# A change to a kernel

A Trainium2 kernel in raw Bass. Each change is traced through the code before it is run; then its result is given, and at the end why.

## The inputs

From the reference program:

~~~python
D_MODEL = 1024
BATCH = 1
SEQ = 1024
DEPTH = 2
N_MIXERS = 2
PLE_DIM = 256
EPS = 1e-6
NEG_BIG = -1e30
A_HEADS = 16
A_KV_HEADS = 4
A_GROUP = A_HEADS // A_KV_HEADS
A_HEAD_DIM = D_MODEL // A_HEADS
A_WIDTH = A_HEADS * A_HEAD_DIM
A_KV_WIDTH = A_KV_HEADS * A_HEAD_DIM
A_IN = A_WIDTH + 2 * A_KV_WIDTH + A_WIDTH
WINDOW = 128
BLOCK = 128
B_HEADS = 16
B_NOPE = 64
B_ROPE = 32
B_VDIM = 64
B_WIDTH = B_HEADS * B_VDIM
Q_LORA = 384
KV_LORA = 256
B_IN = Q_LORA + KV_LORA + B_ROPE + B_WIDTH
ROPE_THETA = 10000.0
Q_BLOCK = 128
N_A = (DEPTH + 1) // 2
N_B = DEPTH // 2
DEPTH_2 = 1
SSM_HEADDIM = 64
SSM_HEADS = 16
SSM_INNER = SSM_HEADS * SSM_HEADDIM
SSM_GROUPS = 2
SSM_HPG = SSM_HEADS // SSM_GROUPS
SSM_STATE = 64
CONV_K = 4
CHUNK = 128
CONV_DIM = SSM_INNER + 2 * SSM_GROUPS * SSM_STATE
ATT_HEADS = 8
ATT_HEADDIM = 128
ATT_INNER = ATT_HEADS * ATT_HEADDIM
N_BRANCHES = 2
IN_COLS = int(sum(IN_SPLITS))
_drawn_inputs = setup_inputs
def setup_inputs(seed=0):
    out = dict(first_inputs(seed))
    for name, value in second_inputs(seed + 1).items():
        if name != "x":
            out[name + "_2"] = value
    return out
def setup_inputs(seed=0):
    import zlib
    import numpy as np
    out = dict(_drawn_inputs(seed))
    spreads = {}
    factors = {'norm_g': 4.57,
     'a_sink': 45.376,
     'b_q_norm': 8.0,
     'b_kv_norm': 8.0,
     'ple_norm_g': 4.572,
     'b_ada_2': 7.773,
     'norm_w_2': 4.378,
     'conv_b_2': 25.476,
     'd_skip_2': 38.096,
     'ssm_norm_w_2': 6.324,
     'b_gate_2': 31.485}
    for name, (base, spread) in spreads.items():
        noise = np.random.default_rng([zlib.crc32(name.encode()), seed]).standard_normal(out[name].shape)
        drawn = base * np.exp(spread * noise) if base else spread * noise
        out[name] = __import__('jax').numpy.asarray(drawn.astype(out[name].dtype))
    for name, factor in factors.items():
        out[name] = (out[name] * factor).astype(out[name].dtype)
    return out
~~~

## The kernel

This version passes the check below. Parts that the changes do not touch are left out, as marked.

~~~python
from contextlib import ExitStack
import concourse.bass as bass
from concourse import mybir
F32 = mybir.dt.float32
F32R = mybir.dt.float32r
ALU = mybir.AluOpType
ACT = mybir.ActivationFunctionType
AX = mybir.AxisListType.X
P = 128
T = 1024
H = 512
EPS = 1e-6
# ... lines 13 to 103 left out
        self.at, self.sems, self.count, self.owner, self.last, self.seen = {}, {}, {}, {}, {}, {}
# ... lines 105 to 109 left out
    def up(self, e, name, *key, by=1):
        what = name[2:] if name[:2] in ("a ", "b ", "c ") else name.split("/")[0]
        s = self.sem(what)
        assert self.owner.setdefault(what, id(e)) == id(e), name
        self.count[what] += by
        assert (name, *key) not in self.at, (name, *key)
        self.at[(name, *key)] = (what, self.count[what])
        self.last[id(e)] = (what, self.count[what])
        return s, by
    def landed(self, e, name, *key):
        return self.up(e, name, *key, by=16)
    def wait_ge(self, e, *event):
        if self.table is None:
            return
        name, value = self.table[event]
        if self.seen.get((id(e), name), 0) < value:
            self.seen[id(e), name] = value
            e.wait_ge(self.sem(name), value)
# ... lines 128 to 134 left out
        self.at[key] = self.last[id(e)]
def program(nc, io, table):
    xT, pT, wflat, wada, vecs, rows, cst, abias, tabs, out = io
    stack = ExitStack()
    with stack:
        on = Flow(nc, stack, table)
        pe, dv, ac, po, sp = nc.tensor, nc.vector, nc.scalar, nc.gpsimd, nc.sync
# ... lines 142 to 146 left out
        BLK = {}
# ... lines 148 to 152 left out
        def at(off, shape, dt=F32):
            names[0] += 1
            return nc.alloc_sbuf_tensor_at(f"t{names[0]}", shape, dt, offset=off)
# ... lines 156 to 163 left out
        def region(off):
            c = [off]
            def f(shape, dt=F32):
                c[0] += size(shape)
                assert c[0] <= 229344, c[0] - 229344
                return at(c[0] - size(shape), shape, dt)
            return f
        def half(hf):
            return slice(hf * H, hf * H + H)
        ps = stack.enter_context(nc.psum_tensor("ps", [P, 8, H], F32))
# ... lines 174 to 180 left out
        ident, tri = csb[:, 0, :], csb[:, 1, :]
        idr = sb([P, P], F32R)
        mnr = sb([P, P], F32R)
        ones = sb([P, P])
# ... lines 185 to 190 left out
        ada = sb([P, 24])
# ... lines 192 to 194 left out
        OO = UO + 65536
# ... lines 196 to 211 left out
        freed = [[] for _ in range(8)]
        turn = {}
        def next_bank(*bs):
            turn[bs] = turn.get(bs, -1) + 1
            return bs[turn[bs] % len(bs)]
        def wait_bank(b):
            for event in freed[b]:
                on.wait_ge(pe, *event)
        def low(i):
# ... lines 221 to 235 left out
        def w_lo(e, i):
            if i < NW and e is (dv if low(i) == "wlo_dv" else po):
                n = block_width(PLAN[i])
                on.wait_ge(e, "whi", i)
                e.tensor_tensor(wlo[i % 2][:, 0:n], raw[i % 2][:, 0:n], whi[i % 2][:, 0:n], ALU.subtract) \
                    .then_inc(*on.up(e, low(i), i))
# ... lines 242 to 245 left out
        def mm(o, l, r, start, stop):
            return pe.matmul(o, l, r, start=start, stop=stop)
# ... lines 248 to 251 left out
        def lin(i, hf, b, hi, lo, need, frees, mid=None):
            nk, m, wh, wl = block(i)
            on.wait_ge(pe, "whi", i)
            on.wait_ge(pe, low(i), i)
# ... lines 256 to 265 left out
        def total(st, hf, b, acc, *need):
# ... lines 267 to 269 left out
            mm(ps[:, b, :], ones[:, :], acc[:, half(hf)], True, True).then_inc(*on.up(pe, "sums/tot", st, hf))
            freed[b] = [("ln", st, hf)]
        def rstd(st, hf, b, acc, n):
            on.wait_ge(ac, "sums/tot", st, hf)
            ac.activation(acc[:, half(hf)], ps[:, b, :], ACT.Ln, bias=eps[:, 0:1], scale=1.0 / n).then_inc(*on.up(ac, "ln", st, hf))
            on.wait_ge(ac, "ln", st, hf)
            ac.activation(acc[:, half(hf)], acc[:, half(hf)], ACT.Exp, scale=-0.5).then_inc(*on.up(ac, "rstd", st, hf))
# ... lines 277 to 283 left out
        bank = {}
        mneg = tmp[0][:, 0:P]
        def setup():
# ... lines 287 to 289 left out
            sp.dma_start(row[:, :], rows[:, 576:592]).then_inc(*on.landed(sp, "cst", 3))
# ... lines 291 to 318 left out
        def stage_a():
            V, Z = BLK["av"], BLK["az"]
# ... lines 321 to 325 left out
            def tensor():
                for k in range(8):
                    for j in range(2):
                        nk, m, wh, wl = block(V[j])
                        on.wait_ge(pe, "whi", V[j])
                        on.wait_ge(pe, low(V[j]), V[j])
# ... lines 332 to 356 left out
            def scalar():
# ... lines 358 to 372 left out
                for n in range(8):
                    for hf in range(2):
                        if hf:
                            w_hi(Z[n] + 2)
                        for q in turns[2 * hf:2 * hf + 2] if n == 0 else ():
# ... lines 378 to 380 left out
                            ac.activation(to, src, ACT.Copy).then_inc(*on.up(ac, "vh", *q))
# ... lines 382 to 386 left out
            def vector():
# ... lines 388 to 407 left out
                for n in range(8):
                    for hf in range(2):
                        for q in turns[2 * hf:2 * hf + 2] if n == 0 else ():
                            on.wait_ge(dv, "vh", *q)
                            hi, to, src = turned(q)
                            dv.tensor_tensor(to, src, hi, ALU.subtract).then_inc(*on.up(dv, "vl", *q))
                        on.wait_ge(dv, "mm", Z[n], hf)
                        to, before = T_z[n, hf]
                        on.wait_ge(dv, *before)
                        dv.tensor_tensor(to, ps[:, bank[Z[n], hf], :], RA[:, half(hf)], ALU.mult).then_inc(*on.up(dv, "zs", "A", n, hf))
                    for c in range(6):
                        to = adacc[:, c * H:(c + 1) * H]
                        on.wait_ge(dv, f"ada{c}", n)
# ... lines 421 to 429 left out
            def sync():
                for i in V:
                    w_load(i + 4)
                for n in range(8):
                    w_load(Z[n] + 4)
                    for k in (0, 1) if n == 0 else (n + 1,):
                        for c in range(6) if k < 8 else ():
# ... lines 437 to 440 left out
                            sp.dma_start(adr[c][:, :], wada[k * P:(k + 1) * P, c * H:(c + 1) * H]).then_inc(*on.landed(sp, f"ada{c}", k))
# ... lines 442 to 452 left out
        def stage_attn_a():
# ... lines 454 to 485 left out
            def ada_sums():
# ... lines 487 to 492 left out
                t.then_inc(*on.up(pe, "sums/ada"))
# ... lines 494 to 538 left out
            def scalar():
                def exps(i):
# ... lines 541 to 546 left out
                    ac.activation(M[:, 12:16], M[:, 12:16], ACT.Exp).then_inc(*on.up(ac, "a exp sink", i))
                def pt_hi(i):
                    for j in range(around(i)[1]):
# ... lines 550 to 553 left out
                        ac.activation(PTh[:, j, :, :], src, ACT.Copy).then_inc(*on.up(ac, "a pT_hi", i, j))
                def project(g):
                    for hf, src, ready in k_pieces(g):
                        if g % 2 == 0:
# ... lines 558 to 562 left out
                            ac.activation(kq2[64 * hf:64 * hf + 64, :], kq[64:128, :], ACT.Copy).then_inc(*on.up(ac, "k2", g, hf))
                        for x in range(2):
# ... lines 565 to 567 left out
                            ac.activation(Kh[64 * x:64 * x + 64, half(hf)], src, ACT.Copy).then_inc(*on.up(ac, "kqh", "k", g, hf, x))
                    for n in range(2):
                        for hf in range(2):
# ... lines 571 to 575 left out
                            for w in range(2):
                                ac.activation(QQ[0:64, 2 * n + w, half(hf)], kq[64 * w:64 * w + 64, :], ACT.Copy).then_inc(*on.up(ac, "kqh", "q", g, n, hf, w))
                for i in range(NA + 3):
                    if i % 8 == 0 and i < NA:
                        project(i // 8)
                        if i == 0:
                            on.wait_ge(ac, "ada", 2)
# ... lines 583 to 593 left out
            def vector():
# ... lines 595 to 629 left out
                def ada_out():
                    on.wait_ge(dv, "sums/ada")
                    dv.tensor_tensor(ada[:, :], ps[:, bank["ada"], 0:24], vec[:, VOFF["bada"]:VOFF["bada"] + 24], ALU.add).then_inc(*on.up(dv, "ada"))
                    on.wait_ge(dv, "ada")
                    dv.scalar_tensor_tensor(gsc[:, :], ada[:, 8:16], 1.0, vec[:, VOFF["nw2"]:VOFF["nw2"] + 8], ALU.add, ALU.mult) \
                        .then_inc(*on.up(dv, "ada", 1))
                    on.wait_ge(dv, "ada", 1)
                    dv.tensor_tensor(gsc[:, :], gsc[:, :], vec[:, VOFF["fng"]:VOFF["fng"] + 8], ALU.mult).then_inc(*on.up(dv, "ada", 2))
# ... lines 638 to 670 left out
                def pt_lo(i):
                    for j in range(around(i)[1]):
                        on.wait_ge(dv, "a pT_hi", i, j)
                        src = ps[:, (6, 0, 1)[j], :].rearrange("p (r q) -> p r q", r=4)
                        dv.tensor_tensor(PTl[:, j, :, :], src, PTh[:, j, :, :], ALU.subtract).then_inc(*on.up(dv, "a pT_lo", i, j))
                for i in range(NA + 3):
                    if i % 8 == 0 and i < NA:
                        project(i // 8)
                        if i == 0:
                            ada_out()
                            on.wait_ge(dv, "ada", 2)
# ... lines 682 to 698 left out
            def gpsimd():
# ... lines 700 to 705 left out
                for i in range(NA + 3):
                    if i % 8 == 0 and i < NA:
# ... lines 708 to 710 left out
                        if i == 0:
                            on.wait_ge(po, "ada", 2)
# ... lines 713 to 731 left out
            def og_hi(k, hf):
                on.wait_ge(ac, "U free", "pe")
                on.wait_ge(ac, "a og", 8 * (k // 2) + 4 * hf + 3, 1)
                ac.activation(Uh[:, k, half(hf)], OG[:, k, half(hf)], ACT.Copy).then_inc(*on.up(ac, "uh", "O", k, hf))
            def og_lo(e, k, hf):
                name = low_of(og_order, k, hf)
                if e is (dv if name == "ul" else po):
                    on.wait_ge(e, "uh", "O", k, hf)
                    e.tensor_tensor(Ul[:, k, half(hf)], OG[:, k, half(hf)], Uh[:, k, half(hf)], ALU.subtract).then_inc(*on.up(e, name, "O", k, hf))
# ... lines 741 to 809 left out
        def stage_ple(j, st, nxt):
# ... lines 811 to 814 left out
            steps, rows_done, had = [], [], set()
# ... lines 816 to 844 left out
            def vector():
                on.wait_ge(dv, "p_hi", j, 0)
                dv.tensor_tensor(Pl[:, 0, :], praw[0][:, :], Ph[:, 0, :], ALU.subtract).then_inc(*on.up(dv, "p_lo", j, 0))
# ... lines 848 to 897 left out
            def scalar():
                for k in range(2):
                    on.wait_ge(ac, f"p{k}", j)
                    ac.activation(Ph[:, k, :], praw[k][:, :], ACT.Copy).then_inc(*on.up(ac, "p_hi", j, k))
# ... lines 902 to 914 left out
            def gpsimd():
                on.wait_ge(po, "p_hi", j, 1)
                po.tensor_tensor(Pl[:, 1, :], praw[1][:, :], Ph[:, 1, :], ALU.subtract).then_inc(*on.up(po, "p_lo_po", j, 1))
# ... lines 918 to 970 left out
        def rope_gpsimd(ta, tb, hi, lo, key):
# ... lines 972 to 977 left out
            po.tensor_tensor(lo, ta[64:96], hi, ALU.subtract).then_inc(*on.up(po, "roped", *key, 2))
            on.settled(po)
        def stage_b():
            LQ, LK, LR, Z = BLK["bq"], BLK["bkv"], BLK["brope"][0], BLK["bz"]
# ... lines 982 to 990 left out
            every = tuple(range(8))
# ... lines 992 to 1041 left out
            def normed(w, C, T_, gain):
                name = "c" + w
                for hf in range(2):
                    for k in range(last[w] + 1):
# ... lines 1046 to 1050 left out
                        if k < 2:
                            on.wait_ge(dv, name + "_hi", k, hf)
                            dv.tensor_tensor(C[1][:, k, half(hf)], to, C[0][:, k, half(hf)], ALU.subtract).then_inc(*on.up(dv, name + "_lo", k, hf))
            def normed_hi(w, C, T_):
                name = "c" + w
                for hf in range(2):
                    rstd(w, hf, bank[w, hf], acc_of[w], dim[w])
                    for k in range(last[w] + 1):
                        on.wait_ge(ac, name, k, hf)
                        ac.activation(C[0][:, k, half(hf)], T_[k, hf][0], ACT.Copy).then_inc(*on.up(ac, name + "_hi", k, hf))
# ... lines 1061 to 1090 left out
            def gpsimd():
# ... lines 1092 to 1095 left out
                for hf in range(2):
                    on.wait_ge(po, "cq_hi", 2, hf)
                    po.tensor_tensor(CQ[1][:, 2, half(hf)], T_q[2, hf][0], CQ[0][:, 2, half(hf)], ALU.subtract).then_inc(*on.up(po, "cq_lo_po", 2, hf))
# ... lines 1099 to 1123 left out
        def stage_attn_b():
# ... lines 1125 to 1214 left out
            def scalar():
# ... lines 1216 to 1219 left out
                for i in range(NI + 4):
                    if 3 <= i < NI + 3:
                        for c in range(2):
# ... lines 1223 to 1226 left out
                            ac.activation(to, src, ACT.Copy).then_inc(*on.up(ac, "b pT_hi", i - 3, c))
                    if 1 <= i < NI + 1:
# ... lines 1229 to 1234 left out
                        ac.activation(Pm[u][:, :], o, ACT.Exp, bias=bm[:, c0:c0 + 1], accum_out=bm[:, c0 + 1:c0 + 2]).then_inc(*on.up(ac, "b exp", i - 1))
                    if i >= 5 and i % 2:
# ... lines 1237 to 1241 left out
                        ac.activation(t[vr, 0:256], ps[64:128, 6, 0:256], ACT.Copy).then_inc(*on.up(ac, "b out_lo", p))
# ... lines 1243 to 1250 left out
            def pair_ac(r, s):
                if s < 2:
# ... lines 1253 to 1257 left out
                    ac.activation(vb[s][:, :], ps[:, bank[HV[r], s], :], ACT.Copy).then_inc(*on.up(ac, "vb", r, s))
                else:
# ... lines 1260 to 1263 left out
                    ac.activation(to, src, ACT.Copy).then_inc(*on.up(ac, "b v_hi", r, s - 2))
# ... lines 1265 to 1271 left out
            def head_ac(h, s):
                hf = s % 2
                if s < 2:
# ... lines 1275 to 1279 left out
                    ac.activation(Qs[h % 2][0][0:64, half(hf)], ps[0:64, bank[HQ[h], hf], :], ACT.Copy, scale=B_SCALE).then_inc(*on.up(ac, "q_hi", h, hf))
                else:
# ... lines 1282 to 1287 left out
                    ac.activation(Ks[h % 2][0][0:64, half(hf)], src, ACT.Copy).then_inc(*on.up(ac, "k_hi", h, hf))
                    if h % 2 == 0:
                        if h:
                            on.wait_ge(ac, "k_lo", h - 1, hf)
                        ac.activation(RA[64 * hf:64 * hf + 64, 0:H], ps[64:128, bank[HK[h // 2], hf], :], ACT.Copy).then_inc(*on.up(ac, "b k2", h, hf))
            def vector():
# ... lines 1294 to 1298 left out
                for i in range(NI + 4):
                    if 3 <= i < NI + 3:
                        for c in range(2):
                            on.wait_ge(dv, "b pT_hi", i - 3, c)
                            to, src = turned(i - 3, c, 1)
                            dv.tensor_tensor(to, src, turned(i - 3, c, 0)[0], ALU.subtract).then_inc(*on.up(dv, "b pT_lo", i - 3, c))
# ... lines 1305 to 1331 left out
            def pair_dv(r, s):
                if s >= 2:
                    to, src = v_turned(r, s - 2, 1)
                    on.wait_ge(dv, "b v_hi", r, s - 2)
                    dv.tensor_tensor(to, src, v_turned(r, s - 2, 0)[0], ALU.subtract).then_inc(*on.up(dv, "b v_lo", r, s - 2))
            def head_dv(h, s):
# ... lines 1338 to 1344 left out
                else:
                    src, _ = k_source(h, hf)
                    on.wait_ge(dv, "k_hi", h, hf)
                    dv.tensor_tensor(Ks[h % 2][1][0:64, half(hf)], src, Ks[h % 2][0][0:64, half(hf)], ALU.subtract).then_inc(*on.up(dv, "k_lo", h, hf))
# ... lines 1349 to 1395 left out
        def stage_split_b():
# ... lines 1397 to 1400 left out
            for k, hf in order:
                ready(ac, k, hf)
                ac.activation(Uh[:, k, half(hf)], OG[:, k, half(hf)], ACT.Copy).then_inc(*on.up(ac, "uh", "P", k, hf))
            for e in (dv, po):
                after(e, "end attn B")
                for k, hf in order:
                    name = low_of(order, k, hf)
                    if e is (dv if name == "ul" else po):
                        on.wait_ge(e, "uh", "P", k, hf)
                        e.tensor_tensor(Ul[:, k, half(hf)], OG[:, k, half(hf)], Uh[:, k, half(hf)], ALU.subtract).then_inc(*on.up(e, name, "P", k, hf))
# ... lines 1411 to 1419 left out
        X = region(OO)
        XS = X([P, 8, T])
        BT, CT = X([P, T]), X([P, T])
        XDT = X([P, 8, H])
        BK = X([P, 8, P])
        CB = X([P, 8, P])
        PS = X([P, 8, H])
        MLO = OO + 32768 + 8192 + 16384 + 4096 + 4096 + 16384
        ML = [X([P, T]) for _ in range(2)]
        CP = [X([P, T]), at(YO + 61440, [P, T])]
# ... lines 1430 to 1439 stand in the diff
            rows_ = [(k, hf) for hf in range(2) for k in range(8)]
            T_ = tmps([((k, hf), ("ul", "C", k, hf)) for k, hf in rows_])
            for hf in range(2):
                for st, acc in (("D", RB), ("C", RC)):
                    b = bank[st, hf] = next_bank(*every)
                    total(st, hf, b, acc, ("acc", st, 7, hf))
                    freed[b] = [("norm/both", hf)]
            def vector():
                for hf in range(2):
                    rb, rc = RB[:, half(hf)], RC[:, half(hf)]
                    on.wait_ge(dv, "sums/tot", "C", hf)
# ... lines 1451 to 1462 left out
                for k in range(8):
                    for hf in range(2):
                        h = hT[:, k, half(hf)]
                        on.wait_ge(dv, "rstd", "D", hf)
                        dv.scalar_tensor_tensor(h, h, v("fng", k), RB[:, half(hf)], ALU.mult, ALU.mult).then_inc(*on.up(dv, "x2 out", k, hf))
            def low_part(k, hf):
                on.wait_ge(dv, "uh", "C", k, hf)
                dv.scalar_tensor_tensor(Ul[:, k, half(hf)], T_[k, hf][0], ada[:, k:k + 1], Uh[:, k, half(hf)], ALU.add, ALU.subtract) \
                    .then_inc(*on.up(dv, "ul", "C", k, hf))
            def scalar():
                for hf in range(2):
                    on.wait_ge(ac, "norm/both", hf)
                    ac.activation(RC[:, half(hf)], RC[:, half(hf)], ACT.Ln, bias=eps[:, 1:2], scale=1.0 / T).then_inc(*on.up(ac, "ln", "C", hf))
# ... lines 1476 to 1481 stand in the diff
                    ac.activation(Uh[:, k, half(hf)], T_[k, hf][0], ACT.Identity, bias=ada[:, k:k + 1]).then_inc(*on.up(ac, "uh", "C", k, hf))
                for hf in range(2):
                    ac.activation(RB[:, half(hf)], RB[:, half(hf)], ACT.Ln, bias=eps[:, 0:1], scale=1.0 / (T * EPS)).then_inc(*on.up(ac, "ln", "D", hf))
                for hf in range(2):
                    on.wait_ge(ac, "ln", "D", hf)
                    ac.activation(RB[:, half(hf)], RB[:, half(hf)], ACT.Exp, scale=-0.5).then_inc(*on.up(ac, "rstd", "D", hf))
            def sync():
                for k in range(8):
                    on.wait_ge(sp, "x2 out", k, 1)
                    sp.dma_start(x2d[k], hT[:, k, :]).then_inc(*on.landed(sp, "x2d", k))
            vector()
            scalar()
# ... lines 1494 to 1500 stand in the diff
            XB, DTF = BLK["xbc"], BLK["dtf"][0]
            T_d = tmps([(hf, ("sums/dt T", 0)) for hf in range(2)])
            def dst(n):
                return XS[:, n, :] if n < 8 else (BT, CT)[n - 8][:, :]
            def tensor():
                for q, n in enumerate(X_ORDER):
# ... lines 1507 to 1510 left out
                    for hf in range(2):
                        bank[XB[q], hf] = lin(XB[q], hf, next_bank(*every), Uh, Ul, need_c, [("conv in", q, hf)])
            def step_sizes():
                for hf in range(2):
                    bank[DTF, hf] = lin(DTF, hf, next_bank(*every), Uh, Ul, need_c, [("dt", hf)])
                b = bank["dt"] = next_bank(*every)
                wait_bank(b)
                for hf in range(2):
                    on.wait_ge(pe, "dt", hf)
                    for c in range(4):
                        t = pe.transpose(ps[:, b, (4 * hf + c) * 24:(4 * hf + c + 1) * 24], T_d[hf][0][0:24, c * P:(c + 1) * P], ident[0:24, 0:24])
                t.then_inc(*on.up(pe, "sums/dt T", 0))
                freed[b] = [("steps/soft", 0)]
            def cumsums():
# ... lines 1525 to 1536 stand in the diff
                        softplus()
                    if n == 4:
                        sums()
                    w = VOFF["cw"] + 4 * n
                    for hf in range(2):
                        to, x = dst(n)[:, half(hf)], xin[n % 2]
# ... lines 1543 to 1546 left out
                        on.wait_ge(dv, "steps/xin zero")
# ... lines 1548 to 1552 left out
            def softplus():
                n = [0]
                def done(ins):
                    ins.then_inc(*on.up(dv, "steps/soft", n[0]))
                    on.wait_ge(dv, "steps/soft", n[0])
                    n[0] += 1
                S, E, D, Q = s_[:, :], e_[:, :], d_[:, :], q_[:, :]
                on.wait_ge(dv, "sums/dt T", 0)
                on.wait_ge(dv, "rw")
                done(dv.tensor_tensor(S, ps[:, bank["dt"], 0:192], rw[:, 0:192], ALU.add))
                done(dv.tensor_tensor(S, S, rw[:, 192:384], ALU.mult))
                done(dv.tensor_scalar(E, S, -1.0, None, ALU.mult))
                done(dv.tensor_tensor(E, E, S, ALU.min))
                on.wait_ge(dv, "steps_exp/soft", 0)
                done(dv.tensor_scalar(D, E, 2.0, None, ALU.add))
                done(dv.reciprocal(D, D))
                done(dv.tensor_tensor(E, E, D, ALU.mult))
                done(dv.tensor_tensor(D, E, E, ALU.mult))
                done(dv.tensor_scalar(Q, D, 1.0 / 17, None, ALU.mult))
                for m in (15, 13, 11, 9, 7, 5, 3):
                    done(dv.scalar_tensor_tensor(Q, Q, 1.0 / m, D, ALU.add, ALU.mult))
                done(dv.scalar_tensor_tensor(Q, Q, 1.0, E, ALU.add, ALU.mult))
# ... lines 1575 to 1581 stand in the diff
                dv.tensor_copy(tot[:, :], ps[:, bank["cum"], 192:384]).then_inc(*on.up(dv, "steps/cum out", 1))
                on.wait_ge(dv, "steps/cum out", 1)
                dv.tensor_tensor(dec[:, :, :], tv[:, :, 0:16], nv[:, :, 0:16], ALU.add).then_inc(*on.up(dv, "steps/cum dec"))
                dv.memset(noff[:, 0, :], 0.0).then_inc(*on.up(dv, "steps/noff", 0))
# ... lines 1586 to 1591 stand in the diff
                        for hf in range(2):
                            if hf:
                                w_hi(DTF + 2)
                            to, before = T_d[hf]
                            on.wait_ge(ac, "mm", DTF, hf)
                            on.wait_ge(ac, *before)
                            ac.activation(to[0:24], ps[0:24, bank[DTF, hf], :], ACT.Copy).then_inc(*on.up(ac, "dt", hf))
# ... lines 1599 to 1606 stand in the diff
                        ac.activation(dec[:, :, :], dec[:, :, :], ACT.Exp).then_inc(*on.up(ac, "steps_exp/cum", 1))
                    for hf in range(2):
                        if hf:
                            w_hi(XB[q] + 2)
                        on.wait_ge(ac, "mm", XB[q], hf)
                        earlier = [p for p in range(q) if X_ORDER[p] % 2 == n % 2]
                        if earlier:
                            on.wait_ge(ac, "conv", earlier[-1], 1, 3)
                        ac.activation(xin[n % 2][:, 3 + hf * H:3 + hf * H + H], ps[:, bank[XB[q], hf], :], ACT.Copy).then_inc(*on.up(ac, "conv in", q, hf))
# ... lines 1616 to 1623 left out
            def sync():
                for q, n in enumerate(X_ORDER):
                    if n == 2:
                        on.wait_ge(sp, "ul", "C", 7, 1)
                        on.wait_ge(sp, "x2 out", 7, 1)
                        sp.dma_start(rw[:, :], rows[:, 0:576]).then_inc(*on.landed(sp, "rw"))
# ... lines 1630 to 1637 left out
        def stage_ssd():
# ... lines 1639 to 1654 left out
            T_ = tmps(users)
            sbank = {}
            def everything_in(e):
                on.wait_ge(e, "xb", X_ORDER[-1], 1)
                on.wait_ge(e, "steps_exp/cum", 1)
# ... lines 1660 to 1666 stand in the diff
                    on.wait_ge(pe, "xb", 8, 1)
                    transpose4(ps[:, b, :], BT[:, half(c2)]).then_inc(*on.up(pe, "ssd_T/b", c2))
                    freed[b] = [("bk", c2)]
                for g in range(2):
                    rg = slice(64 * g, 64 * g + 64)
                    for c2 in range(2):
                        b = sbank["cb", g, c2] = next_bank(2, 3)
                        wait_bank(b)
                        on.wait_ge(pe, "xb", 9, 1)
                        for c in range(4):
                            cc = slice((4 * c2 + c) * P, (4 * c2 + c + 1) * P)
                            t = mm(ps[:, b, c * P:(c + 1) * P], BT[rg, cc], CT[rg, cc], True, True)
                        t.then_inc(*on.up(pe, "cb", g, c2))
                        freed[b] = [("cb out", g, c2)]
                    segments(8 * g)
                    for c in range(8):
                        b = sbank["xdt", g, c] = next_bank(0, 1, 2, 3, 6, 7)
# ... lines 1684 to 1686 left out
                        for j in range(4):
                            t = pe.transpose(ps[:, b, j * P:(j + 1) * P], XS[:, 4 * g + j, c * P:(c + 1) * P], ident)
                        t.then_inc(*on.up(pe, "ssd_T/x", g, c))
                        freed[b] = [("xdt", g, c)]
                    gate_pe(4 * g, 0)
                    for c in range(7):
                        b = sbank["states", g, c] = next_bank(0, 1, 2, 3)
# ... lines 1694 to 1697 left out
                        freed[b] = [("state", g, c, 1)]
# ... lines 1699 to 1706 left out
                            gate_pe(t, hf)
                on.ends(pe, "end ssd", "pe")
            def gate_pe(t, hf):
                bank[ZS[t], hf] = lin(ZS[t], hf, next_bank(6, 7), Uh, Ul, need_c, [("zs_silu", "C", t, hf)])
            def segments(h):
# ... lines 1712 to 1721 stand in the diff
                rg = slice(64 * g, 64 * g + 64)
                cols = slice(P * (t % 4), P * (t % 4) + P)
                on.wait_ge(pe, "state", g, 6, 1)
                for hf in range(2):
                    wait_bank(hf)
                    for c in range(4):
                        cc = 4 * hf + c
                        x = mm(ps[:, hf, c * P:(c + 1) * P], PS[rg, cc, cols], CT[rg, cc * P:(cc + 1) * P], True, True)
                    x.then_inc(*on.up(pe, "y earlier", t, hf))
                    freed[hf] = [("y decayed", t, hf)]
            def own_chunk(h):
# ... lines 1733 to 1735 left out
                for hf in range(2):
                    b = 2 + hf
                    wait_bank(b)
                    for c in range(4):
                        cc = 4 * hf + c
                        x = mm(ps[vr, b, c * P:(c + 1) * P], XDT[:, cc, 64 * r:64 * r + 64], ML[h % 2][:, cc * P:(cc + 1) * P], True, True)
                    x.then_inc(*on.up(pe, "y", h, hf))
                    freed[b] = [("y own", h // 2, hf)] if h % 2 else []
            def vector():
                everything_in(dv)
                for g in range(2):
                    for c2 in range(2):
                        on.wait_ge(dv, "cb", g, c2)
                        src = ps[:, sbank["cb", g, c2], :].rearrange("p (c n) -> p c n", c=4)
                        dv.tensor_tensor(CB[:, 4 * c2:4 * c2 + 4, :], src, tri.unsqueeze(1).to_broadcast([P, 4, P]), ALU.mult) \
                            .then_inc(*on.up(dv, "cb out", g, c2))
                    weigh_dv(8 * g)
                    for c in range(8):
# ... lines 1754 to 1757 left out
                        dv.tensor_tensor(XDT[:, c, :].rearrange("p (h n) -> p h n", h=8), src, spv[:, c, 8 * g:8 * g + 8].unsqueeze(2).to_broadcast([P, 8, 64]), ALU.mult) \
# ... lines 1759 to 1761 left out
                    for c in range(7):
                        nx = PS[rg, c + 1, :]
                        on.wait_ge(dv, "state", g, c - 1, 1)
                        dv.tensor_tensor(nx.rearrange("p (h n) -> p h n", h=8), PS[rg, c, :].rearrange("p (h n) -> p h n", h=8),
                                         etot[rg, c, 8 * g:8 * g + 8].unsqueeze(2).to_broadcast([64, 8, 64]), ALU.mult).then_inc(*on.up(dv, "state", g, c, 0))
# ... lines 1767 to 1780 left out
            def pair_out(t):
                for hf in range(2):
                    y, E = XS[:, t, half(hf)], CP[t % 2][:, half(hf)]
                    on.wait_ge(dv, "y earlier", t, hf)
                    on.wait_ge(dv, "decay in", 2 * t + 1, hf)
# ... lines 1786 to 1804 left out
            def weigh_dv(h):
                g, M = h // 8, ML[h % 2]
                for hf in range(2):
                    on.wait_ge(dv, "seg", h, hf)
                    if h >= 2:
                        on.wait_ge(dv, "y", h - 2, 1)
                    for c in range(4):
                        cc = 4 * hf + c
# ... lines 1813 to 1817 left out
            def scalar():
                everything_in(ac)
                for c2 in range(2):
                    on.wait_ge(ac, "ssd_T/b", c2)
                    ac.activation(BK[:, 4 * c2:4 * c2 + 4, :].rearrange("p c n -> p (c n)"), ps[:, sbank["bk", c2], :], ACT.Copy).then_inc(*on.up(ac, "bk", c2))
# ... lines 1823 to 1850 left out
            def weigh_ac(h):
                M, E, vr = ML[h % 2], CP[h // 2 % 2], slice(64 * (h % 2), 64 * (h % 2) + 64)
                for hf in range(2):
                    on.wait_ge(ac, "segs", h, hf)
                    ac.activation(M[:, half(hf)], M[:, half(hf)], ACT.Exp).then_inc(*on.up(ac, "l exp", h, hf))
                    if h >= 4:
                        on.wait_ge(ac, "y out", h // 2 - 2, hf)
                    ac.activation(E[vr, half(hf)], ps[vr, 4 + hf, :], ACT.Exp).then_inc(*on.up(ac, "decay in", h, hf))
            def gpsimd():
                everything_in(po)
                for g in range(2):
                    for c in range(7):
# ... lines 1863 to 1865 left out
                        po.tensor_tensor(to.rearrange("p (h n) -> p h n", h=8), XDT[:, c, :].rearrange("p (h n) -> p h n", h=8),
                                         dec[:, c, 8 * g:8 * g + 8].unsqueeze(2).to_broadcast([P, 8, 64]), ALU.mult).then_inc(*on.up(po, "xd", g, c))
# ... lines 1868 to 1954 left out
        Y = region(YO)
# ... lines 1956 to 1959 left out
        Pf = [Y([P, T])] + [at(TMPO + 4096 * i, [P, T]) for i in range(2)]
# ... lines 1961 to 1963 left out
        def stage_attn_c():
# ... lines 1965 to 1976 left out
            def tensor():
                for n in range(8):
                    for hf in range(2):
                        bank[FZ[n], hf] = lin(FZ[n], hf, next_bank(0, 1, 2, 3), Uh, Ul, need_c, [("z", "C", n, hf)])
                for s in range(8):
                    head(0, s, next_bank(4, 5, 6, 7))
# ... lines 1983 to 2002 left out
            def head(h, s, b):
                if parts[s]:
                    W, hf = parts[s]
                    frees = {id(FQ): [("fq_lo", h, hf)], id(FK): [("fk_lo", h, hf)], id(FV): [("vf", h, hf)]}[id(W)]
                    bank[W[h], hf] = lin(W[h], hf, b, Uh, Ul, need_c, frees)
                else:
# ... lines 2009 to 2018 stand in the diff
                s, w = h % 2, i % 2
                nk, qs = width(i), slice(b * P, b * P + P)
                for x in [2 * w] if b < 4 else [2 * w, 2 * w + 1]:
                    wait_bank(x)
                    freed[x] = [("c max", i)]
# ... lines 2024 to 2029 left out
            def turn_p(i):
                b, w = i % 8, i % 3
                for x in [4] if b < 4 else [4, 5]:
                    wait_bank(x)
                    freed[x] = [("c pT_hi", i), ("c pT_lo", i)]
                on.wait_ge(pe, "c probs_dv", i)
                for j in range(b + 1):
                    t = pe.transpose(ps[:, 4 + j // 4, (j % 4) * P:(j % 4 + 1) * P], Pf[w][:, j * P:(j + 1) * P], ident)
                t.then_inc(*on.up(pe, "c pT", i))
            def turn_v(h, c):
# ... lines 2040 to 2042 left out
                freed[5] = [("c v_hi", h, c), ("c v_lo", h, c)]
            def values(p):
# ... lines 2045 to 2054 left out
                freed[6] = [("c og", p)]
            def scalar():
# ... lines 2057 to 2064 left out
                for i in range(NF + 4):
                    if 3 <= i < NF + 3:
# ... lines 2067 to 2070 left out
                        ac.activation(to, src, ACT.Copy).then_inc(*on.up(ac, "c pT_hi", i - 3))
                    if 1 <= i < NF + 1:
                        nk, S, c0 = width(i - 1), Pf[(i - 1) % 3], 4 * ((i - 1) % 4)
                        on.wait_ge(ac, "c shift", i - 1)
                        ac.activation(S[:, 0:nk], S[:, 0:nk], ACT.Exp, bias=fm[:, c0 + 1:c0 + 2], accum_out=fm[:, c0 + 2:c0 + 3]) \
                            .then_inc(*on.up(ac, "c exp", i - 1))
                    if i < NF and i % 8 in (3, 4):
# ... lines 2078 to 2081 left out
                        ac.activation(Vfh[:, 4 * c:4 * c + 4, :], ps[:, 5, :].rearrange("p (a m) -> p a m", a=4), ACT.Copy).then_inc(*on.up(ac, "c v_hi", h, c))
# ... lines 2083 to 2093 left out
            def head_ac(h, s):
                if parts[s]:
# ... lines 2096 to 2100 left out
                    if W is FV:
                        if h:
                            on.wait_ge(ac, "c vT", h - 1, 1)
                        ac.activation(Vf[:, half(hf)], src, ACT.Copy).then_inc(*on.up(ac, "vf", h, hf))
# ... lines 2105 to 2107 left out
                    if W is FQ:
                        ac.activation(Qf[h % 2][0][:, half(hf)], src, ACT.Copy, scale=C_SCALE).then_inc(*on.up(ac, "fq_hi", h, hf))
                    else:
                        ac.activation(Kf[h % 2][0][:, half(hf)], src, ACT.Copy).then_inc(*on.up(ac, "fk_hi", h, hf))
                else:
                    hf = s - 6
                    on.wait_ge(ac, "sums/f", h, hf)
                    if h >= 2:
                        on.wait_ge(ac, "c max", 8 * (h - 2) + 7)
                    for c in range(4):
                        cc = 4 * hf + c
# ... lines 2119 to 2121 left out
            def vector():
# ... lines 2123 to 2126 left out
                for i in range(NF + 4):
# ... lines 2128 to 2134 left out
                    if 3 <= i < NF + 3:
                        on.wait_ge(dv, "c pT_hi", i - 3)
                        to, src = turned(i - 3, PFl)
                        dv.tensor_tensor(to, src, turned(i - 3, PFh)[0], ALU.subtract).then_inc(*on.up(dv, "c pT_lo", i - 3))
# ... lines 2139 to 2195 left out
        def stage_merge():
# ... lines 2197 to 2224 left out
            def scalar():
                for k, hf in order:
                    on.wait_ge(ac, "c og", 4 * k + 2 * hf + 1)
                    ac.activation(OS[0][:, k, half(hf)], OG[:, k, half(hf)], ACT.Copy).then_inc(*on.up(ac, "uh", "A2", k, hf))
# ... lines 2229 to 2244 left out
            def merged_hi(k, hf):
                on.wait_ge(ac, "U free C", "pe")
                on.wait_ge(ac, "merged", k, hf)
                ac.activation(Uh[:, k, half(hf)], OG[:, k, half(hf)], ACT.Copy).then_inc(*on.up(ac, "uh", "M", k, hf))
            def merged_lo(e, k, hf):
                name = low_of(order_m, k, hf)
                if e is (dv if name == "ul" else po):
                    on.wait_ge(e, "uh", "M", k, hf)
                    e.tensor_tensor(Ul[:, k, half(hf)], OG[:, k, half(hf)], Uh[:, k, half(hf)], ALU.subtract).then_inc(*on.up(e, name, "M", k, hf))
            def split_lo(e):
                for k, hf in order:
                    name = low_of(order, k, hf)
                    if e is (dv if name == "ul" else po):
                        on.wait_ge(e, "uh", "A2", k, hf)
                        e.tensor_tensor(OS[1][:, k, half(hf)], OG[:, k, half(hf)], OS[0][:, k, half(hf)], ALU.subtract).then_inc(*on.up(e, name, "A2", k, hf))
# ... lines 2260 to 2309 left out
        def stage_end():
# ... lines 2311 to 2321 left out
            def vector():
                after(dv, "end merge", of=("pe", "ac", "po"))
                for n in range(8):
                    for hf in range(2):
# ... lines 2326 to 2328 left out
                        dv.scalar_tensor_tensor(y, ps[:, bank[CO[n], hf], :], ada[:, 16 + n:17 + n], y, ALU.mult, ALU.add).then_inc(*on.up(dv, "res", n, hf))
# ... lines 2330 to 2377 left out
def build(nc, xT, pT, wflat, wada, vecs, rows, cst, abias, tabs, out):
    aps = (xT, pT, wflat, wada, vecs, rows, cst, abias, tabs)
    draft = type(nc)("TRN2", target_bir_lowering=False, num_devices=1)
    io = [draft.dram_tensor(f"in_{n}", a.shape, F32, kind="ExternalInput").ap() for n, a in enumerate(aps)]
    io.append(draft.dram_tensor("out0", out.shape, F32, kind="ExternalOutput").ap())
    program(nc, (*aps, out), program(draft, io, None))
def kernel(**inputs):
# ... lines 2385 to 2411 left out
    rows = np.ascontiguousarray(np.broadcast_to(r, (P, r.size)))
# ... lines 2413 to 2432 left out
~~~

## The check

Each version is built for the chip and then run in the instruction-level simulator with its race detector on. The run must end, and the outputs must be finite and agree with the reference within bounds. A version can fail by a data race, a semaphore race, a deadlock, NaN or inf, wrong values, a read of memory that it has not written, or a refusal by the build. The simulator fills memory that was never written with NaN and refuses most reads of bytes that still belong to an earlier tile.

## Change 1, to the kernel above

~~~diff
--- before.py
+++ after.py
@@ -1430,10 +1430,11 @@
         xin = [at(MLO, [P, 3 + T]), at(MLO + 4128, [P, 3 + T])]
         rw = X([P, 576])
         s_, e_, d_, q_, sp_ = (X([P, 192]) for _ in range(5))
-        nacs, tot = X([P, 192]), X([P, 192])
+        AF, tot = rw[:, 384:576], d_
+        nacs = X([P, 192])
         dec, etot = X([P, 8, 16]), X([P, 8, 16])
-        Z = region(229344 - 1024)
-        AF, noff = Z([P, 192]), Z([P, 8, 8])
+        Z = region(229344 - 4096 - 384)
+        noff, pick, SG = Z([P, 8, 8]), Z([64, 24], F32R), at(229344 - 4096, [64, T], F32R)
         every = tuple(range(8))
         need_c = lambda k, hf: [("uh", "C", k, hf), ("ul", "C", k, hf)]
         def stage_norm():
@@ -1476,6 +1477,7 @@
                 for hf in range(2):
                     on.wait_ge(ac, "ln", "C", hf)
                     ac.activation(RC[:, half(hf)], RC[:, half(hf)], ACT.Exp, scale=-0.5).then_inc(*on.up(ac, "rstd", "C", hf))
+                on.wait_ge(ac, "ada")
                 for k, hf in rows_:
                     on.wait_ge(ac, "norm/h", k, hf)
                     on.wait_ge(ac, "end ple", 1, "pe")
@@ -1494,7 +1496,6 @@
             sync()
         stage_norm()
         spv = sp_[:, :].rearrange("p (c h) -> p c h", c=8)
-        afv = AF[:, :].rearrange("p (c h) -> p c h", c=8)
         nv = nacs[:, :].rearrange("p (c h) -> p c h", c=8)
         tv = tot[:, :].rearrange("p (c h) -> p c h", c=8)
         def stage_conv():
@@ -1525,12 +1526,23 @@
                 b = bank["cum"] = next_bank(*every)
                 wait_bank(b)
                 on.wait_ge(pe, "steps/decay")
-                mm(ps[:, b, 0:192], tri, AF[:, :], True, True)
-                mm(ps[:, b, 192:384], ones[:, :], AF[:, :], True, True).then_inc(*on.up(pe, "sums/cum"))
+                mm(ps[:, b, 0:192], tri, AF, True, True)
+                mm(ps[:, b, 192:384], ones[:, :], AF, True, True).then_inc(*on.up(pe, "sums/cum"))
                 freed[b] = [("steps/cum out", 1)]
+                for hf in range(2):
+                    b = bank["seg", hf] = next_bank(*every)
+                    wait_bank(b)
+                    for c in range(4):
+                        cc = 4 * hf + c
+                        t = mm(ps[0:24, b, c * P:(c + 1) * P], AF[:, 24 * cc:24 * cc + 24], tri, True, True)
+                    t.then_inc(*on.up(pe, "sums/seg rows", hf))
+                    freed[b] = [("steps/seg low", hf)]
             def vector():
                 for i in range(2):
                     z = dv.memset(xin[i][:, 0:3], 0.0)
+                on.wait_ge(dv, "x2 out", 7, 1)
+                dv.memset(SG[:, :].bitcast(F32), 0.0)
+                dv.tensor_tensor(pick[:, :], ident[0:64, 0:24], ident[0:64, 32:56], ALU.add)
                 z.then_inc(*on.up(dv, "steps/xin zero"))
                 for q, n in enumerate(X_ORDER):
                     if n == 2:
@@ -1575,7 +1587,7 @@
                 done(dv.tensor_scalar(S, S, 0.0, None, ALU.max))
                 done(dv.scalar_tensor_tensor(sp_[:, :], Q, 2.0, S, ALU.mult, ALU.add))
                 on.wait_ge(dv, "steps_exp/soft", 1)
-                dv.scalar_tensor_tensor(AF[:, :], AF[:, :], -1.0, sp_[:, :], ALU.mult, ALU.mult).then_inc(*on.up(dv, "steps/decay"))
+                dv.scalar_tensor_tensor(AF, AF, -1.0, sp_[:, :], ALU.mult, ALU.mult).then_inc(*on.up(dv, "steps/decay"))
             def sums():
                 on.wait_ge(dv, "sums/cum")
                 dv.tensor_scalar(nacs[:, :], ps[:, bank["cum"], 0:192], -1.0, None, ALU.mult).then_inc(*on.up(dv, "steps/cum out", 0))
@@ -1586,6 +1598,9 @@
                 for c in range(1, 8):
                     on.wait_ge(dv, "steps/noff", c - 1)
                     dv.tensor_tensor(noff[:, c, :], noff[:, c - 1, :], tv[:, c - 1, 16:24], ALU.subtract).then_inc(*on.up(dv, "steps/noff", c))
+                for hf in range(2):
+                    on.wait_ge(dv, "steps_exp/seg high", hf)
+                    dv.tensor_tensor(SG[32:56, half(hf)], ps[0:24, bank["seg", hf], :], SG[0:24, half(hf)], ALU.subtract).then_inc(*on.up(dv, "steps/seg low", hf))
             def scalar():
                 for q, n in enumerate(X_ORDER):
                     if n == 2:
@@ -1599,8 +1614,12 @@
                         on.wait_ge(ac, "steps/soft", 3)
                         ac.activation(e_[:, :], e_[:, :], ACT.Exp).then_inc(*on.up(ac, "steps_exp/soft", 0))
                         on.wait_ge(ac, "rw")
-                        ac.activation(AF[:, :], rw[:, 384:576], ACT.Exp).then_inc(*on.up(ac, "steps_exp/soft", 1))
+                        ac.activation(AF, AF, ACT.Exp).then_inc(*on.up(ac, "steps_exp/soft", 1))
                     if n == 4:
+                        for hf in range(2):
+                            on.wait_ge(ac, "sums/seg rows", hf)
+                            on.wait_ge(ac, "steps/xin zero")
+                            ac.activation(SG[0:24, half(hf)], ps[0:24, bank["seg", hf], :], ACT.Copy).then_inc(*on.up(ac, "steps_exp/seg high", hf))
                         on.wait_ge(ac, "steps/cum out", 1)
                         ac.activation(etot[:, :, :], tv[:, :, 0:16], ACT.Exp).then_inc(*on.up(ac, "steps_exp/cum", 0))
                         on.wait_ge(ac, "steps/cum dec")
@@ -1660,7 +1679,7 @@
                 on.wait_ge(e, "steps/noff", 7)
             def tensor():
                 on.wait_ge(pe, "steps_exp/cum", 1)
-                on.wait_ge(pe, "steps/noff", 7)
+                on.wait_ge(pe, "steps/seg low", 1)
                 for c2 in range(2):
                     b = sbank["bk", c2] = next_bank(0, 1)
                     wait_bank(b)
@@ -1712,10 +1731,7 @@
                 for hf in range(2):
                     b = 4 + hf
                     wait_bank(b)
-                    for c in range(4):
-                        lh = afv[:, 4 * hf + c, h:h + 1].to_broadcast([P, P])
-                        t = mm(ps[:, b, c * P:(c + 1) * P], lh, tri, True, True)
-                    t.then_inc(*on.up(pe, "seg", h, hf))
+                    mm(ps[:, b, :], pick[:, h:h + 1].to_broadcast([64, P]), SG[:, half(hf)], True, True).then_inc(*on.up(pe, "seg", h, hf))
                     freed[b] = [("decay in", h, hf)]
             def earlier_chunks(t):
                 g = t // 4
@@ -2009,10 +2025,7 @@
                     hf = s - 6
                     bank["f", h, hf] = b
                     wait_bank(b)
-                    for c in range(4):
-                        lh = afv[:, 4 * hf + c, 16 + h:17 + h].to_broadcast([P, P])
-                        t = mm(ps[:, b, c * P:(c + 1) * P], lh, tri, True, True)
-                    t.then_inc(*on.up(pe, "sums/f", h, hf))
+                    mm(ps[:, b, :], pick[:, 16 + h:17 + h].to_broadcast([64, P]), SG[:, half(hf)], True, True).then_inc(*on.up(pe, "sums/f", h, hf))
                     freed[b] = [("fb", h, hf)]
             def scores(i):
                 h, b = divmod(i, 8)
~~~

### Trace

1. The diff, in order.
 - Allocation: `AF` becomes `rw[:, 384:576]` and `tot` becomes `d_`. `noff` moves, and new `pick` [64,24] F32R and `SG` [64,1024] F32R sit at the top of SBUF.
 - `stage_norm` scalar: a wait on `"ada"`.
 - `afv` is removed.
 - `cumsums`: eight new matmuls into two rotated banks, events `sums/seg rows` 0 and 1, banks freed by `steps/seg low`.
 - Conv `vector`: a wait on `x2 out`, a memset of `SG`, and `pick` from `ident`, placed before `z.then_inc`.
 - `softplus` and scalar: `AF` used as a slice, its Exp in place.
 - `sums` and scalar at n = 4: `SG[0:24]` high, `SG[32:56]` low.
 - `stage_ssd` tensor: wait on `steps/seg low` 1 in place of `steps/noff` 7.
 - `segments` and `head`: four matmuls become one on `pick` and `SG`.

2. Space. `X` holds 94,208 bytes through `CP[0]`: 32768+8192+16384+4096+4096+16384+8192+4096. Then `rw` adds 2304, five tiles 3840, `nacs` 768, `dec` and `etot` 1024. The end is OO+102,144, where it was OO+102,912. The new floor is 229344-4480 = 224,864. `noff` takes 256 bytes there and `pick` 96, ending at 225,216, below `SG` at 225,248; `SG` ends exactly at 229,344. Whether OO+102,144 stays at or below 224,864 depends on `UO`, whose line is left out. The 768 bytes saved agree with a deliberate fit; no total can be formed.

3. Does `AF` inside `rw` lose data? The DMA fills `rw[:, 0:576]`. Under the name `rw`, softplus reads columns 0:192 and 192:384 only. `ac.activation(AF, AF, ACT.Exp)` stands after `on.wait_ge(ac, "rw")`, and the DVE product waits on `steps_exp/soft` 1. Elementwise in place, with disjoint columns, so this closes.

4. Does `tot` in `d_` overwrite a live value? D is last read in the m loop of softplus. Every `done` waits for its own increment, and the copy to `tot` comes later on the same engine after `sums/cum`. No printed later line names `d_`. Closed by the order of `softplus` then `sums`.

5. The increment. `z` is the memset of `xin[1]`, yet `z.then_inc` is called after the two new instructions, so `steps/xin zero` does not cover `SG` or `pick`. Can ACT's write to `SG[0:24]` overtake the memset? ACT also waits on `sums/seg rows`, which PE issues behind `on.wait_ge(pe, "steps/decay")`. That increment belongs to a DVE instruction far behind the memset, with several completed waits in between. The Trainium skill calls the VectorE queue strict FIFO and warns that the drain does not make a read-after-write safe; here the ordering comes through waits on later DVE increments. Counting stays consistent, since no `up` call lies between `z` and its increment. The memset is therefore ordered by a different line from the apparent one.

6. `pick`. It is read first by `segments`, after PE waits on `steps/seg low` 1, a DVE event issued long after `pick` with many self-waits between. Its rows: `ident[0:64, 0:24]` has a one at r = h and `ident[0:64, 32:56]` at r = 32+h. Column h thus selects rows h and 32+h. Both SBUF inputs start at partition 0, so the two-quadrant hang of the VectorE page is avoided.

7. Shapes and values. For cc = 0, `AF[:, 0:24]` as stationary gives out[h, t] = sum over k of AF[k,h]·tri[k,t], at columns 0:128 of the bank. For cc = 5 (hf = 1, c = 1) it takes `AF[:, 120:144]` into columns 128:256. For cc = 7, columns 168:192 go to 384:512. The old broadcast form gave the same row on every partition. The new `mm` sums high and low rows multiplied by one, so 16+h still selects the forget head and the layout `hf*512 + c*128` matches. Rows 24:32 and 56:64 of `SG` are zero by the memset, so no NaN enters the K = 64 sum. High plus low keeps near-fp32 precision.

8. Operand legality. The subtraction reads PSUM partitions 0:24 and `SG[0:24]` and writes 32:56, one PSUM input, start partitions at quadrant boundaries. Outputs of 512 columns fill one bank. `SG` is zeroed through `bitcast(F32)`, then written as F32R by ACT and DVE. Could the build object to an F32R operand partly written as F32? Zero needs no rounding, but the builder's check is not printed; this stays a residual risk.

9. Deadlock at n = 4. ACT waits on `sums/seg rows` hf; PE produces those straight after `sums/cum`, needing only banks used eight turns earlier. DVE runs `sums`, then waits on `steps_exp/seg high` 0 and 1, which ACT issues before its waits on `steps/cum out` 1 and `steps/cum dec`. Those two DVE events precede the seg waits. PE's later `lin` may wait on `steps/seg low`, but nothing in the high or low chain needs a later `lin`. The exact call place of `cumsums` is left out; no cycle appears in the printed lines.

10. Bank sharing. DVE reads bank `seg` hf after ACT's read of it has incremented `seg high` hf, and the bank returns on `seg low`. While DVE reads hf 0, ACT reads hf 1 in another bank. No collision.

11. Removed wait `steps/noff` 7 on PE: `steps/seg low` 1 is a later count of the same `steps` semaphore, so it implies the former. DVE's low write itself waited on ACT's high, so PE sees both.

12. Earlier users of the top bytes. The memset follows `on.wait_ge(dv, "x2 out", 7, 1)`, the last read of `RB`, which hints that the wait exists for that tile. Later tiles in `stage_attn_c` near the top are in lines left out; nothing printed conflicts. The `"ada"` wait on ACT is already met by its earlier wait on `"ada"` 2, so it adds nothing.

13. Weighing: the riskiest access is ACT's write to `SG[0:24]` against the DVE memset. It closes through `on.wait_ge(ac, "sums/seg rows", hf)` and PE's wait on `steps/decay`. What remains is placement at the top of SBUF and the F32 zeroing of an F32R tile, neither contradicted by a printed line. The forecast is that the version passes.

Verdict before the run: it passes the check (chance of passing: 73 in 100).

### Result

The version passed the check. It also gave the right result on a Trainium2 chip.

## Why change 1 passed

A near version failed with a data race:

~~~text
RaceCondition: Single-core race (core 0)
WRITE(t112_18678) without proper synchronization with prior op READ(t28_76) which is DVE instruction #1909, but this WRITE is only synchronized with DVE instructions through #1892.
[cut]
~~~

From that version to this one:

~~~diff
--- before.py
+++ after.py
@@ -1541,5 +1541,6 @@
                 for i in range(2):
                     z = dv.memset(xin[i][:, 0:3], 0.0)
-                dv.memset(at(229344 - 4096, [64, T])[:, :], 0.0)
+                on.wait_ge(dv, "x2 out", 7, 1)
+                dv.memset(SG[:, :].bitcast(F32), 0.0)
                 dv.tensor_tensor(pick[:, :], ident[0:64, 0:24], ident[0:64, 32:56], ALU.add)
                 z.then_inc(*on.up(dv, "steps/xin zero"))
~~~

The easiest break is in `stage_conv`. `SG` takes the top 4096 bytes, and its first write is a DVE memset at the head of `vector()`. The near version has that memset without `on.wait_ge(dv, "x2 out", 7, 1)`, through an anonymous `at(229344 - 4096, [64, T])`. The checker refused it: the write to `t112` was synchronized with DVE only through #1892, while the read of `t28` is DVE #1909. The message names only the read as DVE; the write is taken to be the memset, from the repair, which makes both sides DVE. The checker then does not count queue order as protection here.

The message does not name the tile `t28`. Likely it is `RB`, read by the sixteen `x2 out` instructions over `RB[:, half(hf)]`. The wait names the last of them, (7, 1), so all have completed before `SG` is written. The other difference, writing `SG` through `bitcast(F32)`, orders nothing.

The later accesses hold too. ACT writes `SG[0:24]` only after `sums/seg rows`. PE issues that after `steps/decay`, a DVE count behind the memset. PE reads after `steps/seg low` 1.

The deciding rule, an explicit wait even between two DVE instructions, comes from the message and the repair. The Trainium skill's VectorE page calls the drain no data-visibility fence, but its measured stale cases are read-after-write. It does not settle this write-after-read on the chip, and no chip run of the near version is shown.

The trace in hindsight. The forecast was right. Step 12 decided it: it quotes the `x2 out` wait before the memset and ties it to `RB`, which is likely the `t28` of the message. Step 13 ranked ACT's write against the memset as riskiest, a different pair that step 5 closes correctly. The byte totals recount: 94,208, then OO+102,144 and a floor of 224,864. The pass settles two open doubts: step 2's fit, which rested on the left-out `UO`, and step 8's F32R question, as the build accepted it. Step 9 rested on the unseen call place of `cumsums`, and step 12 on unseen later tiles near the top; the run met no fault in either.

To carry over. When a raw Bass change places a new tile over bytes that an earlier tile used, find the last access of the old tile and the wait that covers it before the first write, even when both instructions are on DVE.
